# A change to a kernel

A Trainium2 kernel in raw Bass. Each change is traced through the code before it is run; then its result is given, and at the end why.

## The inputs

From the reference program:

~~~python
D_MODEL = 1024
BATCH = 1
SEQ = 512
DEPTH = 2
CTX_LEN = 256
GRID_W = 64
EPS = 1e-6
FOURIER_GROUPS = 4
FOURIER_GD = 64
FOURIER_W = FOURIER_GROUPS * FOURIER_GD
ATT_HEADS = 8
ATT_KV_HEADS = 2
ATT_GROUP = ATT_HEADS // ATT_KV_HEADS
HEAD_DIM = 64
ATT_W = ATT_HEADS * HEAD_DIM
ATT_KV_W = ATT_KV_HEADS * HEAD_DIM
HG_HEADS = 4
HG_DK = 64
HG_DV = 64
HG_W = HG_HEADS * HG_DK
MIX_W = FOURIER_W + ATT_W + HG_W
OFF_FOURIER = 0
OFF_Q = OFF_FOURIER + FOURIER_W
OFF_K = OFF_Q + ATT_W
OFF_V = OFF_K + ATT_KV_W
OFF_FF = OFF_V + ATT_KV_W
OFF_FB = OFF_FF + HG_W
OFF_I = OFF_FB + HG_W
OFF_HQ = OFF_I + HG_W
OFF_G = OFF_HQ + HG_W
PROJ_W = OFF_G + HG_W
D_FF = -(-8 * D_MODEL // (3 * 256)) * 256
ROPE_THETA = 10000.0
Q_BLOCK = 128
HG_CHUNK = 64
N_EVEN = (DEPTH + 1) // 2
N_ODD = DEPTH // 2
D_FF_2 = 2816
NORM_EPS = 1e-6
ATTN_HEADS = 8
ATTN_WIDTH = ATTN_HEADS * HEAD_DIM
ROT_DIM = HEAD_DIM // 4
ROPE_THETA_2 = 500000.0
MOBA_BLOCK = 256
MOBA_TOPK = 3
MOBA_Q_CHUNK = 32
def setup_inputs(seed=0):
    out = dict(first_inputs(seed))
    for name, value in second_inputs(seed + 1).items():
        if name != "x":
            out[name + "_2"] = value
    return out
def setup_inputs(seed=0):
    import zlib
    import numpy as np
    out = dict(_drawn_inputs(seed))
    spreads = {}
    factors = {'q_norm': 8.0,
     'k_norm': 8.0,
     'hg_norm': 4.688,
     'lru_gate_a_b_2': 39.458,
     'lru_gate_x_b_2': 8.0}
    for name, (base, spread) in spreads.items():
        noise = np.random.default_rng([zlib.crc32(name.encode()), seed]).standard_normal(out[name].shape)
        drawn = base * np.exp(spread * noise) if base else spread * noise
        out[name] = __import__('jax').numpy.asarray(drawn.astype(out[name].dtype))
    for name, factor in factors.items():
        out[name] = (out[name] * factor).astype(out[name].dtype)
    return out
~~~

## The kernel

This version passes the check below. Parts that the changes do not touch are left out, as marked.

~~~python
import numpy as np
import concourse.bass as bass
from concourse import mybir
F32 = mybir.dt.float32
F32R = mybir.dt.float32r
U8 = mybir.dt.uint8
ALU = mybir.AluOpType
ACT = mybir.ActivationFunctionType
AX_X = mybir.AxisListType.X
P = 128
D = 1024
NC = D // P
SEQ, CTX = 512, 256
TOK = SEQ + CTX
BANK = 512
DEPTH = 2
HD = 64
# ... lines 18 to 21 left out
MOD = 6 * NC
SH_A, SC_A, G_A, SH_F, SC_F, G_F = (NC * j for j in range(6))
# ... lines 24 to 30 left out
    at, n = {}, 0
# ... lines 32 to 36 left out
        at[name] = n
# ... lines 38 to 41 left out
    at, n = {}, 0
# ... lines 43 to 54 left out
FIRST, N_PANELS = panel_starts()
# ... lines 56 to 62 left out
def entered_stages():
    return {FIRST[name] for l in range(DEPTH) for name in (f"a{l}.up0", f"in{l}", f"b{l}.up0")}
def wide_starts():
    return entered_stages() | {FIRST[f"out{l}"] for l in range(DEPTH)}
def split_steps():
    at, n, wide = {}, 1, wide_starts()
    for i in range(N_PANELS):
        at[i] = []
# ... lines 71 to 77 left out
        if i == FIRST["out0"] - 1:
            at["mo"] = [n]
            n += 1
        assert n > i + 1 or i == N_PANELS - 1, i
# ... lines 82 to 88 stand in the diff
    def __init__(self, sem, by=1):
        self.sem, self.by, self.n, self.at, self.final = sem, by, 0, {}, False
    def up(self, instruction, *keys):
        instruction.then_inc(self.sem, self.by)
        self.n += self.by
        for key in keys:
            self.at[key] = self.n
    def mark(self, *keys):
        for key in keys:
            self.at[key] = self.n
    def __getitem__(self, key):
        if self.final:
            return self.sem, self.at[key]
        return self.sem, self.at.get(key, 1)
    def now(self):
        return self.sem, max(self.n, 1)
# ... lines 105 to 110 left out
def program(nc, xT, cvec, cols, panels, ada_panels, w_four, lru_gates, mats, rope1, rope2, dft_x, dft_c, masks,
            causal, head_mask, head_rows, out):
    def semaphore(name):
        return nc.semaphore(name).__enter__()
    block_summed = Signal(semaphore("block_summed"))
    matmul_done = Signal(semaphore("matmul_done"))
    panel_high = Signal(semaphore("panel_high"))
    panel_low = Signal(semaphore("panel_low"))
    scalar_wrote = Signal(semaphore("scalar_wrote"))
    vector_wrote = Signal(semaphore("vector_wrote"))
    gpsimd_wrote = Signal(semaphore("gpsimd_wrote"))
    panel_landed = [Signal(semaphore(f"panel_landed_{s}"), 16) for s in range(2)]
    start_landed = [Signal(semaphore(f"start_landed_{s}"), 16) for s in range(8)]
    ada_landed = [Signal(semaphore(f"ada_landed_{s}"), 16) for s in range(2)]
# ... lines 125 to 138 stand in the diff
        def __init__(self, at):
            self.at = at
        def take(self, name, shape, dt=F32):
# ... lines 142 to 146 left out
    X = keep.take("X", [P, NC, TOK])
    raw = keep.take("raw", [P, 2, PANEL])
    WH = [keep.take(f"WH{s}", [P, NC, 2 * P], F32R) for s in range(2)]
    WL = [keep.take(f"WL{s}", [P, NC, 2 * P], F32R) for s in range(2)]
    C = keep.take("C", [P, NCOL])
    M = keep.take("M", [P, mats.shape[1], P])
    mod = keep.take("mod", [P, DEPTH, MOD, 2])
    SQ = [keep.take(f"SQ{s}", [P, TOK]) for s in range(2)]
    SS = keep.take("SS", [P, TOK])
    RS = keep.take("RS", [P, TOK])
# ... lines 157 to 160 left out
    eps = keep.take("eps", [P, 1])
    one = keep.take("one", [P, 1])
    RC = keep.take("RC", [P, TOK // P])
    cv = keep.take("cv", [P, NC, 32])
    HM = keep.take("HM", [P, 4])
    sh = keep.take("sh", [P, NC, 32])
    shb = keep.take("shb", [P, 4])
    PS = nc.psum_tensor("PS", [P, 8, BANK], F32).__enter__()
    ONES, EYE, BO, RQ, D0, D1, R0, R1, R2, DC, DS = (M[:, j, :] for j in range(11))
    first = -(-keep.at // 256) * 256
    shelf = Shelf(first)
    ring_start = [shelf.take(f"ada_start{s}", [P, NC, 2 * P]) for s in range(6)]
    mix1 = []
# ... lines 174 to 221 left out
    def ffn_buffers(name, at, n, order=("XH", "XL", "HH", "HL")):
# ... lines 223 to 228 left out
    YS = [shelf.take(f"YS{s}", [P, SEQ]) for s in range(2)]
# ... lines 230 to 264 left out
    def emit(te, ac, ve, gp, sp):
        emptied = {}
        def bank(b, signal, *key):
            emptied[b] = (signal, key)
        def wait_bank(b):
            if b in emptied:
                signal, key = emptied[b]
                te.wait_ge(*signal[key])
# ... lines 273 to 281 left out
        def flat(a, n):
            return PS[:, a:a + 2, :].rearrange("p b n -> p (b n)")[:, 0:n]
        def sp_panels():
            for n in range(N_PANELS):
                if n == FIRST["wo0"] + 2:
                    sp_ada_panels()
# ... lines 288 to 293 stand in the diff
                if g >= 2:
                    sp.wait_ge(*T[("at0", "O", g - 2)])
                next_ada_landed[g % 2].up(sp.dma_start(mix1[0]["at_ada"][g % 2].rearrange("p k n -> p (k n)"),
                                                  ada_panels[MOD // 2 + g]), ("at0", g))
        def ac_split(n):
            s = slot_of(n)
            ac.wait_ge(*panel_landed[n % 2][n])
            if earlier_of(n) is not None:
                ac.wait_ge(*B[("panel", earlier_of(n))])
            H.up(ac.activation(WH[s].rearrange("p k n -> p (k n)"), raw[:, n % 2, :], ACT.Copy), n)
        def ve_split(n):
            s = slot_of(n)
            ve.wait_ge(*H[n])
            L.up(ve.tensor_tensor(WL[s].rearrange("p k n -> p (k n)"), raw[:, n % 2, :],
                                  WH[s].bitcast(F32).rearrange("p k n -> p (k n)"), ALU.subtract), n)
        def te_gemm(name, n, nk, XH, XL, ctx, ready, evac, beside=None, start=0):
            p0 = FIRST[name]
            for p in range(start, n):
                s = slot_of(p0 + p)
                te.wait_ge(*L[p0 + p])
                for j in range(2):
# ... lines 315 to 320 left out
                    for k in range(nk):
                        if m == 0:
                            ready(k)
                        for q, (w, x) in enumerate(((WH, XH), (WH, XL), (WL, XH))):
                            st, end = k == 0 and q == 0, k == nk - 1 and q == 2
                            lhsT = w[s][:, k, j * P:(j + 1) * P]
                            t = te.matmul(PS[:, j, :], lhsT, x[:, k, 0:SEQ], start=st, stop=end)
                            if ctx:
                                t = te.matmul(PS[:, 2 + j, 0:CTX], lhsT, x[:, k, SEQ:TOK], start=st, stop=end)
                    B.up(t, (name, m))
                    if j == 1:
                        B.mark(("panel", p0 + p))
# ... lines 333 to 338 stand in the diff
                s, j = slot_of(p0 + m // 2), m % 2
                for q, (w, x) in enumerate(((WH, XH), (WH, XL), (WL, XH))):
# ... lines 341 to 347 left out
            for k in range(NC):
# ... lines 349 to 351 left out
                for m in range(4):
                    if k == 0:
                        te.wait_ge(*L[p0 + m // 2])
# ... lines 355 to 358 left out
            for m in range(4, 2 * n):
                te.wait_ge(*L[p0 + m // 2])
# ... lines 361 to 367 left out
        def ac_gemm(name, n, evac, beside=None):
            for p in range(n):
                if FIRST[name] + p not in ENTERED:
                    for q in SPLITS[FIRST[name] + p]:
                        ac_split(q)
                for j in range(2):
                    if beside:
                        beside(p, j)
                    evac(2 * p + j, j)
                if beside:
                    beside(p, 2)
        def ve_gemm(name, n, evac, beside=None):
            for p in range(n):
                if FIRST[name] + p not in ENTERED:
                    for q in SPLITS[FIRST[name] + p]:
                        ve_split(q)
                for j in range(2):
                    if beside:
                        beside(p, j)
                    evac(2 * p + j, j)
                if beside:
                    beside(p, 2)
        def te_sum(name, c, ctx):
            if c == 0:
                wait_bank(6)
                wait_bank(7)
            te.wait_ge(*A[(name, "square", c)])
            for a, b, q in spans(ctx):
                t = te.matmul(PS[:, 6 + q, 0:b - a], ONES, SQ[c % 2][:, a:b], start=c == 0, stop=c == NC - 1)
            T.up(t, (name, "sum", c))
# ... lines 398 to 443 stand in the diff
                    ahead(c)
                if c >= 2:
                    if not shift and c % 2:
                        ve.wait_ge(*G[(name, "XL", c - 2)])
                for a, b, q in spans(ctx):
# ... lines 449 to 457 stand in the diff
                    for a, b, q in spans(ctx):
# ... lines 459 to 464 stand in the diff
            for c in range(NC):
                ac.wait_ge(*V[(name, "scaled", c)])
                if free:
                    free(c)
                for a, b, q in spans(ctx):
                    t = ac.activation(XH[:, c, a:b], SQ[c % 2][:, a:b], ACT.Identity,
                                      bias=shift(c, q) if shift else 0.0)
                A.up(t, (name, "XH", c))
        def te_normed(name, shift):
            return lambda k: te.wait_ge(*(V if shift or k % 2 == 0 else G)[(name, "XL", k)])
# ... lines 475 to 489 left out
        def te_raw(name, run, XH, XL, ctx, norm_ctx, evac):
            p0 = FIRST[run]
            s = slot_of(p0)
            def bias_parts():
                te.wait_ge(*A[(name, "shift")])
# ... lines 495 to 499 left out
                                      stop=i == 1 and k >= 4, skip_group_check=True)
                T.up(t, (name, "bias parts"))
# ... lines 502 to 510 stand in the diff
                s = slot_of(p0 + p)
                for k in range(NC):
                    ready(k)
                    for j in range(2):
                        if k == 0:
                            te.wait_ge(*L[p0 + p])
# ... lines 517 to 519 left out
                        for q, (w, x) in enumerate(((WH, XH), (WH, XL), (WL, XH))):
                            st, end = k == 0 and q == 0, k == NC - 1 and q == 2
# ... lines 522 to 525 left out
                        if k == NC - 1:
                            B.up(t, (run, 2 * p + j))
                            evac(2 * p + j, at + j)
                    if k == NC - 1:
                        B.mark(("panel", p0 + p))
                    else:
# ... lines 532 to 541 stand in the diff
            bias_parts()
            panel(0, 0, lambda k: te.wait_ge(*V[(name, "raw", k)]), raw_done)
            panel(1, 4, te_normed(name, True), lambda k, t: None)
# ... lines 545 to 564 stand in the diff
        def ve_halves(name, XH, XL, src, n, N):
            for c in range(n):
# ... lines 567 to 571 left out
        def gp_ada(name, into, signal, panel, back=None):
            if back:
                gp.wait_ge(*back)
            signal.up(gp.dma_start(into.rearrange("p k n -> p (k n)"), ada_panels[panel]), (name, panel))
        def te_ada_parts(name, panel, ring, landed, m):
            te.wait_ge(*landed[(name, panel)])
            wait_bank(4 + m % 2)
            for k in range(NC):
                g = slice(k % 4 * 32, k % 4 * 32 + 32)
                t = te.matmul(PS[g, 4 + m % 2, 0:2 * P], cv[:, k, :], ring[:, k, :], start=k < 4, stop=k >= 4,
                              skip_group_check=True)
            T.up(t, (name, "parts", panel))
        def te_ada_sum(name, panel, AD, m, by):
            te.wait_ge(*by[(name, "parts", panel)])
            wait_bank(6 + m % 2)
            for j in range(2):
                t = te.matmul(PS[:, 6 + m % 2, 2 * j:2 * j + 2], AD[m % 2][:, j * P:(j + 1) * P], HM[:, 2:4],
                              start=True, stop=True)
            T.up(t, (name, "ada", panel))
            bank(6 + m % 2, V, name, "mod", panel)
        def ac_ada_parts(name, panel, AD, m):
            ac.wait_ge(*T[(name, "parts", panel)])
            if (name, m % 2) in ada_use:
                ac.wait_ge(*T[(name, "ada", ada_use[name, m % 2])])
            ada_use[name, m % 2] = panel
            A.up(ac.activation(AD[m % 2][:], PS[:, 4 + m % 2, 0:2 * P], ACT.Copy), (name, "parts", panel))
        def ve_ada_parts(name, panel, AD, m):
            ve.wait_ge(*T[(name, "parts", panel)])
            if (name, m % 2) in ada_use:
                ve.wait_ge(*T[(name, "ada", ada_use[name, m % 2])])
            ada_use[name, m % 2] = panel
            V.up(ve.tensor_copy(AD[m % 2][:], PS[:, 4 + m % 2, 0:2 * P]), (name, "parts", panel))
        def ve_ada_bias(name, panel, m, n=2):
            ve.wait_ge(*T[(name, "ada", panel)])
            ve_ada_add(name, panel, panel, PS[:, 6 + m % 2, 0:4], n)
        def ve_ada_add(name, panel, key, sums, n):
            l, p = panel // (MOD // 2), panel % (MOD // 2)
            scales = SC_A <= 2 * p < SC_A + NC or SC_F <= 2 * p < SC_F + NC
            bias = col("b_ada", l * MOD + p * 2, 2).unsqueeze(2).broadcast_to([P, 2, n])
            V.up(ve.scalar_tensor_tensor(mod[:, l, p * 2:p * 2 + 2, 0:n],
                                         sums.rearrange("p (a b) -> p a b", a=2)[:, :, 0:n],
# ... lines 613 to 645 stand in the diff
                back = T[(name, "parts", start + m - 2)] if m >= 2 else slots_used[m] if slots_used else None
                gp_ada(name, b["ada"][m % 2], ada_landed[m % 2], start + m, back)
# ... lines 648 to 707 stand in the diff
            if l == 0:
                return [(0, UN // 2, True)]
# ... lines 710 to 715 left out
        def te_project(l):
            b = mix1[l]
            for at, to, ctx in project_spans(l):
                name = run_of(l, at)
                def evac(m, to, name=name, ctx=ctx, raw=l and at == 0):
                    bank(to, *((V, name, "raw", m) if raw and m < 2 else (A, name, "x", m)))
# ... lines 722 to 732 stand in the diff
                ac_enter1("wi1", run_of(1, 0), b["XH"], True, gain_of(l, SH_A))
            else:
                ac_normed("wi0", b["XH"], True, gain_of(l, SH_A))
            for at, to, ctx in project_spans(l):
                name = run_of(l, at)
                def evac(m, j, name=name, at=at):
                    first = l and at == 0
                    if first and m < 2:
                        return
# ... lines 742 to 754 stand in the diff
                    u = b["U"][:, 2 * at + m, :]
                    if l and at == 0 and m < 2:
                        ve.wait_ge(*B[(name, m)])
                        V.up(ve.tensor_tensor(u[:, 0:SEQ], PS[:, j, :], RS[:, 0:SEQ], ALU.mult), (name, "raw", m))
                        ve.wait_ge(*V.now())
                        V.up(ve.tensor_scalar(u[:, 0:SEQ], u[:, 0:SEQ], shb[:, 2 * m:2 * m + 1], None, ALU.add))
# ... lines 761 to 767 stand in the diff
            te.wait_ge(*A[(name, "hsq")])
            for a in range(0, N, BANK):
                wait_bank(to + a // BANK)
                t = te.matmul(PS[:, to + a // BANK, 0:min(N, a + BANK) - a], BO, SQ[sq][:, a:min(N, a + BANK)],
# ... lines 772 to 774 left out
        def ac_head_rsqrt(name, dst, N, to):
            ac.wait_ge(*T[(name, "hms")])
            A.up(ac.activation(dst[:, 0:N], flat(to, N), ACT.Ln, bias=eps[:]))
            ac.wait_ge(*A.now())
# ... lines 779 to 785 left out
        def ve_head_scale(name, dst, src, N, gain):
            ve.wait_ge(*V.now())
# ... lines 788 to 811 left out
        def ve_rotate_cos(name, dst, plain, cos, N):
            V.up(ve.tensor_tensor(SQ[1][:, 0:N], plain, cos[:, 0:N], ALU.mult), (name, "cos"))
            ve.wait_ge(*V.now())
# ... lines 815 to 827 left out
        def te_attend(name, b, tiles, Q, K, Vt, kv_ready, prep, panels=None):
            n = len(tiles)
            def beside(g):
                c, t = divmod(g, n)
                if prep and t < len(prep.parts) and c + 1 < 4:
                    prep.te(c + 1, t, 6 + g % 2)
            def scores(g):
                c, t = divmod(g, n)
                q0, k0, nk, dm = tiles[t]
                if t == 0:
                    te.wait_ge(*G[(name, c, "QR")])
# ... lines 839 to 915 left out
        def ac_attend(name, b, tiles, scale, other=None, panels=None):
            n = len(tiles)
            def beside(g, s):
                c, t = divmod(g, n)
                if other:
                    other(c, 2 * t + s)
            def exps(g, h):
# ... lines 923 to 928 left out
                A.up(ac.activation(b["PB"][h][:, 0:nk], flat(2 * h, nk), ACT.Exp, bias=b["nmax"][h][:],
                                   scale=scale(g // n, q0, h), accum_out=b["rsum"][g % 2][:, h:h + 1]), (name, "exp", g, h))
# ... lines 931 to 960 left out
        def ve_attend(name, b, tiles, dest, mask, scale, prep, other=None, panels=None):
            n = len(tiles)
            def beside(g, s):
                c, t = divmod(g, n)
                if other:
                    other(c, 2 * t + s)
                if prep and s and t < len(prep.parts) and c + 1 < 4:
                    prep.ve(c + 1, t, 6 + g % 2)
# ... lines 969 to 1533 left out
                        V.up(ve.tensor_copy(S[:, 1], new), (name, "S", d))
# ... lines 1535 to 1571 left out
        def ve_square_sum(name, key, u, n, first=False):
            ve.wait_ge(*A[key])
            if not first:
                ve.wait_ge(*V.now())
            V.up(ve.tensor_tensor(SS[:, 0:n], SS[:, 0:n], SQ[u][:, 0:n], ALU.add), (name, "SS"), key + ("added",))
# ... lines 1577 to 1582 left out
        def te_out1(l):
            b, name, ctx = mix1[l], f"wo{l}", l == 0
            fence(te, f"hg{l}")
            def evac(m, j):
                bank(j, V, name, "x", m)
                if ctx:
                    bank(2 + j, V, name, "x", m)
            te_gemm(name, 4, NC, b["XHo"], b["XLo"], ctx, te_halves(name), evac)
        def ac_out1(l):
# ... lines 1592 to 1594 left out
            def evac(m, j):
                ac.wait_ge(*V[(name, "x", m)])
                if m >= 2:
                    ac.wait_ge(*V[(name, "square", m - 2, "added")])
                A.up(ac.activation(SQ[j][:, 0:n], X[:, m, 0:n], ACT.Square), (name, "square", m))
                ac_raw(f"ff{l}", ffn[f"ff{l}"]["XH"], m, l == 0, gain_of(l, SC_F))
            ac_shift(f"ff{l}", l, SH_F, l == 0)
            ac_gemm(name, 4, evac)
        def ve_out1(l):
# ... lines 1604 to 1607 left out
            def evac(m, j):
                ve_add_to_x(name, l, G_A, m, j, l == 0)
                ve_square_sum(f"ff{l}", (name, "square", m), j, n)
                ve_raw(f"ff{l}", ffn[f"ff{l}"]["XH"], ffn[f"ff{l}"]["XL"], m, l == 0, gain_of(l, SC_F))
# ... lines 1612 to 1634 left out
        def ac_ffn1(l):
# ... lines 1636 to 1639 left out
            for g, nk in enumerate(GROUPS):
                up, down = f"{name}.up{g}", f"{name}.down{g}"
                def evac_up(m, j):
                    c = m // 2
                    if j == 0:
                        raw = g == 0 and m == 0
                        ac.wait_ge(*(V[(up, "gated")] if raw else B[(up, m)]))
# ... lines 1647 to 1657 left out
                def evac_down(m, j):
                    if g == len(GROUPS) - 1:
                        ac.wait_ge(*V[(down, "x", m)])
                        if m >= 2:
                            ac.wait_ge(*V[(down, "square", m - 2, "added")])
# ... lines 1663 to 1669 left out
        def ve_ffn1(l):
# ... lines 1671 to 1674 left out
            for g, nk in enumerate(GROUPS):
# ... lines 1676 to 1680 left out
                def evac_up(m, j):
                    c, raw = m // 2, g == 0 and m < 2
                    if raw:
                        ve.wait_ge(*B[(up, m)])
                        ve.wait_ge(*V[(name, "XL", NC - 1)])
                        times_root(SQ[0] if j else b["GA"], j, (up, "up" if j else "gated"))
                    if j == 1:
                        ve.wait_ge(*B[(up, m)])
# ... lines 1689 to 1710 left out
        RN = YS[0]
        def te_enter(before):
            te_stats(before, False, False)
        def entering(name):
            return SPLITS[FIRST[name if name in FIRST else f"{name}.up0"]]
        def ac_enter(name, before, ended_stage, XH, g):
            ac_stats(before, False, False)
            fence(ac, ended_stage)
            for c in range(NC):
                ac.wait_ge(*V[(name, "x", c)])
                A.up(ac.activation(XH[:, c, :], X[:, c, 0:SEQ], ACT.Identity, scale=col("pre", g * NC + c)),
                     (name, "XH", c))
# ... lines 1723 to 1729 stand in the diff
            ve.wait_ge(*V.now())
            ve.wait_ge(*A[(before, "RS")])
# ... lines 1732 to 1767 left out
        def ac_square_sum(name, m, src):
            if m >= 3:
                ac.wait_ge(*V[(name, "square", m - 2, "added")])
# ... lines 1771 to 1809 left out
        def ve_ffn2(name, before, ended_stage, g3, start, x):
# ... lines 1811 to 1813 left out
            ve.wait_ge(*A[(name, "RS")])
            for g, nk in enumerate(GROUPS):
                up, down = f"{name}.up{g}", f"{name}.down{g}"
                def gated(c):
                    ve.wait_ge(*B[(up, 2 * c)])
# ... lines 1819 to 1833 left out
                        V.up(ve.tensor_tensor(SQ[c][:, 0:SEQ], PS[:, place(2 * c + 1), :], RN[:], ALU.mult), (up, "up", c))
# ... lines 1835 to 1878 left out
        def te_in2(l):
            b, name = mix2[l], f"in{l}"
            te_enter(f"a{l}.y")
            def evac(m, to):
                bank(to, V, name, "u", m)
# ... lines 1884 to 1894 left out
            def evac(m, j):
                ve.wait_ge(*B[(name, m)])
                V.up(ve.tensor_tensor(b["U"][:, chunk_of(l, m), :], PS[:, place(m), :], RN[:], ALU.mult), (name, "u", m))
                if l and m >= 2 * NC:
                    ve_short_conv(b, name, m - 2 * NC, b["y"][j])
# ... lines 1900 to 1990 left out
                V.up(ve.tensor_scalar(b["sp"][:], b["sp"][:], 1.0, None, ALU.add), ("lru", "1+e"))
# ... lines 1992 to 1994 left out
                V.up(ve.tensor_tensor(b["sp"][:], b["sp"][:], b["sq"][:], ALU.add))
                ve.wait_ge(*V.now())
                V.up(ve.tensor_scalar(b["sp"][:], b["sp"][:], -8.0, None, ALU.mult), ("lru", "sp"))
# ... lines 1998 to 2002 left out
                V.up(ve.tensor_scalar(r, r, b["sp"][:, c:c + 1], None, ALU.mult))
# ... lines 2004 to 2083 left out
        def te_out2(l):
            b, name = mix2[l], f"out{l}"
            def evac(m, to):
                bank(to, A, name, "square", m)
            te_wide(name, 4, b["XHr"], b["XLr"], te_halves(name), evac)
        def ac_out2(l, before):
# ... lines 2090 to 2093 left out
            def evac(m, j):
                ac.wait_ge(*B[(name, m)])
                A.up(ac.activation(b["U"][:, 8 + m, :], PS[:, place(m), :], ACT.Copy), (name, "u", m))
                ac_square_sum(name, m, PS[:, place(m), :])
# ... lines 2098 to 2108 left out
        def ac_end():
            ac_stats("b1.y", False, False)
            for c in range(NC):
                ac.wait_ge(*V[("end", "x", c)])
                out_landed.up(ac.dma_start(out[:, c, :], X[:, c, 0:SEQ]), "out")
        def ve_end():
            ve_stats("b1.y", False)
            ve.wait_ge(*V.now())
            ve.wait_ge(*A[("b1.y", "RS")])
# ... lines 2118 to 2126 left out
        def sync_program():
            sp_start()
            sp_panels()
            sp.wait_ge(*out_landed["out"])
# ... lines 2131 to 2154 left out
        def tensor_program():
# ... lines 2156 to 2171 left out
            for l in range(DEPTH):
# ... lines 2173 to 2180 left out
                ended(f"out{l}", B, T)
                te_ffn2(f"b{l}", f"out{l}")
                ended(f"b{l}", B, T)
# ... lines 2184 to 2190 stand in the diff
                    fence(ac, "ff0")
                ac_project(l)
                ended(f"wi{l}", A)
# ... lines 2194 to 2213 left out
                ended(f"out{l}", A)
                ac_ffn2(f"b{l}", f"out{l}", f"out{l}", 3 * l + 2)
                ended(f"b{l}", A)
# ... lines 2217 to 2223 stand in the diff
                    fence(ve, "ff0")
                ve_project(l)
                ended(f"wi{l}", V)
# ... lines 2227 to 2315 left out
        for part in range(2):
# ... lines 2317 to 2344 left out
    both = np.concatenate([gate.reshape(D, DFF // P, P), up.reshape(D, DFF // P, P)], 2).reshape(D, 2 * DFF)
    both = column_panels(both)
    out, at = [], 0
# ... lines 2348 to 2351 left out
def lay_out(a):
    a = {k: np.asarray(v) for k, v in a.items()}
    x = np.concatenate([a["x"][0], a["ctx"][0]], 0)
    xT = np.ascontiguousarray(x.T.reshape(NC, P, TOK).transpose(1, 0, 2))
# ... lines 2356 to 2364 left out
    parts = []
# ... lines 2366 to 2378 left out
    ada = np.concatenate([column_panels(a["w_ada"][l]) for l in range(DEPTH)], 0)
# ... lines 2380 to 2385 left out
    return dict(xT=xT, cvec=cvec, cols=np.ascontiguousarray(cols), panels=panels, ada_panels=ada, w_four=w_four,
                lru_gates=gates, **tables())
# ... lines 2388 to 2399 left out
~~~

## The check

Each version is built for the chip and then run in the instruction-level simulator with its race detector on. The run must end, and the outputs must be finite and agree with the reference within bounds. A version can fail by a data race, a semaphore race, a deadlock, NaN or inf, wrong values, a read of memory that it has not written, or a refusal by the build. The simulator fills memory that was never written with NaN and refuses most reads of bytes that still belong to an earlier tile.

## Change 1, to the kernel above

~~~diff
--- before.py
+++ after.py
@@ -82,7 +82,7 @@
         assert i + 1 not in wide or n > i + 2, i
     return at
 SPLITS = split_steps()
-ENTERED = entered_stages() | {FIRST["ff0.up0"], FIRST["wi1"], FIRST["ff1.up0"]}
+ENTERED = entered_stages() | {0} | {FIRST[name] + p for name in ("ff0.up0", "wi1", "ff1.up0") for p in range(2)}
 def place(m):
     return {4: 4, 5: 7}.get(m, m if m < 4 else m % 2)
 class Signal:
@@ -125,14 +125,14 @@
     next_ada_landed = [Signal(semaphore(f"next_ada_landed_{s}"), 16) for s in range(2)]
     const_landed = Signal(semaphore("const_landed"), 16)
     cvec_landed = Signal(semaphore("cvec_landed"), 16)
-    x_landed = Signal(semaphore("x_landed"), 16)
+    x_landed = [Signal(semaphore(f"x_landed_{i}"), 16) for i in range(4)]
     table_landed = Signal(semaphore("table_landed"), 16)
     heads_landed = Signal(semaphore("heads_landed"), 16)
     out_landed = Signal(semaphore("out_landed"), 16)
     B, T, H, L, A, V, G = (block_summed, matmul_done, panel_high, panel_low, scalar_wrote, vector_wrote,
                            gpsimd_wrote)
-    signals = [B, T, H, L, A, V, G, const_landed, cvec_landed, x_landed, table_landed, heads_landed, out_landed]
-    signals += panel_landed + start_landed + ada_landed + next_ada_landed
+    signals = [B, T, H, L, A, V, G, const_landed, cvec_landed, table_landed, heads_landed, out_landed]
+    signals += x_landed + panel_landed + start_landed + ada_landed + next_ada_landed
     arena = nc.sbuf_tensor("arena", [P, 219 * 256], F32).__enter__()
     base = 4352
     class Shelf:
@@ -288,6 +288,8 @@
                 if n >= 2:
                     sp.wait_ge(*L[n - 2])
                 panel_landed[n % 2].up(sp.dma_start(raw[:, n % 2, :], panels[n]), n)
+                if n == 0:
+                    sp_x()
         def sp_ada_panels():
             fence(sp, "fo0")
             for g in range(MOD // 2):
@@ -333,6 +335,25 @@
                     evac(m, j)
                 if beside:
                     beside(p, 2)
+        def te_first(name, XH, XL, ready, beside, evac):
+            p0 = FIRST[name]
+            for k in range(NC):
+                beside(k)
+                ready(k)
+                for j in range(2):
+                    if k == 0:
+                        te.wait_ge(*L[p0])
+                        wait_bank(j)
+                        wait_bank(2 + j)
+                    for q, (w, x) in enumerate(((WH, XH), (WH, XL), (WL, XH))):
+                        st, end = k == 0 and q == 0, k == NC - 1 and q == 2
+                        lhsT = w[0][:, k, j * P:(j + 1) * P]
+                        te.matmul(PS[:, j, :], lhsT, x[:, k, 0:SEQ], start=st, stop=end)
+                        t = te.matmul(PS[:, 2 + j, 0:CTX], lhsT, x[:, k, SEQ:TOK], start=st, stop=end)
+                    if k == NC - 1:
+                        B.up(t, (name, j))
+                        evac(j, j)
+            B.mark(("panel", p0))
         def te_wide(name, n, XH, XL, ready, evac, beside=None, root=None):
             p0 = FIRST[name]
             def step(m, k):
@@ -398,46 +419,46 @@
         def te_stats(name, ctx, summed):
             te_root(name, ctx, summed)
             te_spread_root(name, ctx, summed)
-        def te_root(name, ctx, summed=False):
+        def te_root(name, ctx, summed=False, to=5):
             if summed:
                 te.wait_ge(*A[(name, "SS")])
             else:
                 te.wait_ge(*V[(name, "SS")])
-            wait_bank(5)
+            wait_bank(to)
             for j in range((TOK if ctx else SEQ) // P):
-                t = te.matmul(PS[:, 5, j:j + 1], SS[:, j * P:(j + 1) * P], one[:], start=True, stop=True)
+                t = te.matmul(PS[:, to, j:j + 1], SS[:, j * P:(j + 1) * P], one[:], start=True, stop=True)
             T.up(t, (name, "part"))
-            bank(5, A, name, "root")
-        def te_spread_root(name, ctx, summed=False):
+            bank(to, A, name, "root")
+        def te_spread_root(name, ctx, summed=False, to=6):
             if not summed:
-                wait_bank(6)
+                wait_bank(to)
                 if ctx:
-                    wait_bank(7)
+                    wait_bank(to + 1)
             te.wait_ge(*V[(name, "inv")])
             for j in range((TOK if ctx else SEQ) // P):
-                t = te.matmul(PS[:, 6 + j // 4, (j % 4) * P:(j % 4 + 1) * P], RC[:, j:j + 1].broadcast_to([P, P]), EYE,
+                t = te.matmul(PS[:, to + j // 4, (j % 4) * P:(j % 4 + 1) * P], RC[:, j:j + 1].broadcast_to([P, P]), EYE,
                               start=True, stop=True)
             T.up(t, (name, "bc"))
-            bank(6, A, name, "RS")
+            bank(to, A, name, "RS")
             if ctx:
-                bank(7, A, name, "RS")
-        def ac_stats(name, ctx, summed, into=RS, between=()):
+                bank(to + 1, A, name, "RS")
+        def ac_stats(name, ctx, summed, into=RS, part=5, bc=6, between=()):
             n = TOK if ctx else SEQ
             if summed:
                 ac.wait_ge(*T[(name, "sum", NC - 1)])
                 A.up(ac.activation(SS[:, 0:n], flat(6, n), ACT.Copy), (name, "SS"))
             ac.wait_ge(*T[(name, "part")])
-            A.up(ac.activation(RC[:, 0:n // P], PS[:, 5, 0:n // P], ACT.Sqrt, bias=eps[:],
+            A.up(ac.activation(RC[:, 0:n // P], PS[:, part, 0:n // P], ACT.Sqrt, bias=eps[:],
                                scale=1.0 / P if summed else 1.0 / D), (name, "root"))
             for q in between:
                 ac_split(q)
             ac.wait_ge(*T[(name, "bc")])
-            A.up(ac.activation(into[:, 0:n], flat(6, n), ACT.Copy), (name, "RS"))
+            A.up(ac.activation(into[:, 0:n], flat(bc, n), ACT.Copy), (name, "RS"))
         def ve_stats(name, ctx):
             n = (TOK if ctx else SEQ) // P
             ve.wait_ge(*A[(name, "root")])
             V.up(ve.reciprocal(RC[:, 0:n], RC[:, 0:n]), (name, "inv"))
-        def ve_normed(name, XH, XL, ctx, gain, shift, ahead=None):
+        def ve_normed(name, XH, XL, ctx, gain, shift, ahead=None, after=None):
             ve.wait_ge(*A[(name, "RS")])
             def scale(c):
                 if ahead:
@@ -449,9 +470,10 @@
                     t = ve.scalar_tensor_tensor(SQ[c % 2][:, a:b], X[:, c, a:b], gain(c, q), RS[:, a:b],
                                                 ALU.mult, ALU.mult)
                 V.up(t, (name, "scaled", c))
+            late = (4, 6) if ahead else ()
             scale(0)
             for c in range(NC):
-                if c + 1 < NC:
+                if c + 1 < NC and c + 1 not in late:
                     scale(c + 1)
                 if shift or c % 2 == 0:
                     ve.wait_ge(*A[(name, "XH", c)])
@@ -459,6 +481,10 @@
                         t = ve.scalar_tensor_tensor(XL[:, c, a:b], SQ[c % 2][:, a:b], shift(c, q) if shift else 0.0,
                                                     XH[:, c, a:b].bitcast(F32), ALU.add, ALU.subtract)
                     V.up(t, (name, "XL", c))
+                    if after:
+                        after(c)
+                    if c + 1 in late:
+                        scale(c + 1)
                     if c + 2 < NC:
                         ve.wait_ge(*V.now())
         def ac_normed(name, XH, ctx, shift, free=None):
@@ -502,9 +528,8 @@
                 bank(4, A, name, "bias parts")
             def bias_sum():
                 te.wait_ge(*A[(name, "bias parts")])
-                wait_bank(5)
                 for j in range(2):
-                    t = te.matmul(PS[:, 5, 2 * j:2 * j + 2], RS[:, j * P:(j + 1) * P], HM[:, 2:4], start=True, stop=True)
+                    t = te.matmul(PS[:, 5, P + 2 * j:P + 2 * j + 2], RS[:, j * P:(j + 1) * P], HM[:, 2:4], start=True, stop=True)
                 T.up(t, (name, "bias"))
                 bank(5, V, name, "bias")
             def panel(p, at, ready, done):
@@ -532,10 +557,9 @@
                         done(k, t)
             def raw_done(k, t):
                 T.up(t, (name, "raw", k))
-                if k == 0:
-                    bias_sum()
                 if k == 1:
                     te_root(name, norm_ctx)
+                    bias_sum()
                 if k == (2 if ctx else 3):
                     te_spread_root(name, norm_ctx)
             te.wait_ge(*L[p0])
@@ -545,20 +569,22 @@
         def ac_enter1(name, run, XH, norm_ctx, shift):
             ac.wait_ge(*T[(name, "bias parts")])
             A.up(ac.activation(RS[:, 0:2 * P], PS[:, 4, 0:2 * P], ACT.Copy), (name, "bias parts"))
-            for q in SPLITS[FIRST[run]]:
-                ac_split(q)
-            ac_stats(name, norm_ctx, False)
+            ac_stats(name, norm_ctx, False, between=SPLITS[FIRST[run]])
             def free(c):
                 ac.wait_ge(*(T[(name, "raw", c)] if c < NC - 1 else B[(run, 1)]))
             ac_normed(name, XH, norm_ctx, shift, free)
+            for q in SPLITS[FIRST[run] + 1]:
+                ac_split(q)
         def ve_enter1(name, run, XH, XL, norm_ctx, gain, shift):
+            ve_stats(name, norm_ctx)
             ve.wait_ge(*T[(name, "bias")])
-            V.up(ve.tensor_copy(shb[:], PS[:, 5, 0:4]), (name, "bias"))
-            ve_stats(name, norm_ctx)
+            V.up(ve.tensor_copy(shb[:], PS[:, 5, P:P + 4]), (name, "bias"))
             for q in SPLITS[FIRST[run]]:
                 ve_split(q)
             V.up(ve.memset(SS[:, 0:TOK if norm_ctx else SEQ], 0.0))
             ve_normed(name, XH, XL, norm_ctx, gain, shift)
+            for q in SPLITS[FIRST[run] + 1]:
+                ve_split(q)
         def ac_halves(name, XH, src, n, N):
             for c in range(n):
                 A.up(ac.activation(XH[:, c, 0:N], src(c)[:, 0:N], ACT.Copy), (name, "XH", c))
@@ -613,33 +639,35 @@
                                          1.0 if scales else 0.0, bias, ALU.add, ALU.add),
                  (name, "mod", key), (name, "mods"))
         ada_use = {}
-        plans = {2: ("P0", "S0 P1", "S1 P2", "S2 P3", "S3")}
-        def ada_steps(start, rounds, p, j):
-            x = 2 * (p % 2) + j
-            if (j == 2 and x != 4) or p // 2 >= 4:
+        def ada_steps(p, j):
+            x = 2 * p + j - 2
+            if p == 0 or j == 2:
                 return []
-            return [(what[0], int(what[1]), start + (p // 2) * 2 * rounds + int(what[1]))
-                    for what in plans[rounds][x].split()]
-        def te_ada(name, b, start, rounds):
+            if x == 0:
+                return [("P", 0), ("P", 1)]
+            if x == 1:
+                return [("S", 0), ("S", 1), ("P", 2)]
+            return [("S", x)] + ([("P", x + 1)] if x + 1 < MOD // 2 - NC else [])
+        def te_ada(name, b):
             def beside(p, j):
-                for what, m, panel in ada_steps(start, rounds, p, j):
+                for what, m in ada_steps(p, j):
                     if what == "P":
-                        te_ada_parts(name, panel, b["ada"][m % 2], ada_landed[m % 2], m)
-                        bank(4 + m % 2, A, name, "parts", panel)
+                        te_ada_parts(name, NC + m, b["ada"][m % 2], ada_landed[m % 2], m)
+                        bank(4 + m % 2, A, name, "parts", NC + m)
                     else:
-                        te_ada_sum(name, panel, b["AD"], m, A)
+                        te_ada_sum(name, NC + m, b["AD"], m, A)
             return beside
-        def ac_ada(name, b, start, rounds):
+        def ac_ada(name, b):
             def beside(p, j):
-                for what, m, panel in ada_steps(start, rounds, p, j):
+                for what, m in ada_steps(p, j):
                     if what == "P":
-                        ac_ada_parts(name, panel, b["AD"], m)
+                        ac_ada_parts(name, NC + m, b["AD"], m)
             return beside
-        def ve_ada(name, start, rounds, n=2):
+        def ve_ada(name):
             def beside(p, j):
-                for what, m, panel in ada_steps(start, rounds, p, j):
+                for what, m in ada_steps(p, j):
                     if what == "S":
-                        ve_ada_bias(name, panel, m, n)
+                        ve_ada_bias(name, NC + m, m)
             return beside
         def gp_ada_all(name, b, start, n, slots_used):
             for m in range(n):
@@ -648,60 +676,103 @@
         START = [0, 4, 1, 5, 2, 6, 3, 7]
         def sp_start():
             cvec_landed.up(sp.dma_start(cv[:], cvec))
-            x_landed.up(sp.dma_start(X[:, :, :], xT))
+        def sp_x():
+            for i in range(4):
+                x_landed[i].up(sp.dma_start(X[:, 2 * i:2 * i + 2, :], xT[:, 2 * i:2 * i + 2, :]))
         def gp_start():
             const_landed.up(gp.dma_start(C[:], cols))
             const_landed.up(gp.dma_start(M[:], mats))
             const_landed.up(gp.dma_start(HM[:], head_mask), "all")
+            gp.wait_ge(*x_landed[0].now())
             for s, panel in enumerate(START):
                 gp_ada("st", ring_start[s], start_landed[s], panel)
         def ac_start():
             ac.wait_ge(*cvec_landed.now())
             A.up(ac.activation(cv[:], cv[:], ACT.Silu), "cv")
+            ac_split(0)
             ac.wait_ge(*A["cv"])
             A.up(ac.activation(sh[:], cv[:], ACT.Copy, scale=0.0))
-            ac.wait_ge(*x_landed.now())
             ac.wait_ge(*V["consts"])
             for c in range(NC):
-                if c >= 2:
-                    ac.wait_ge(*T[("wi0", "sum", c - 2)])
-                A.up(ac.activation(SQ[c % 2][:, 0:TOK], X[:, c, :], ACT.Square), ("wi0", "square", c))
-            ac_stats("wi0", True, True)
+                if c % 2 == 0:
+                    ac.wait_ge(*x_landed[c // 2].now())
+                if c >= 3:
+                    ac.wait_ge(*V[("wi0", "square", c - 2, "added")])
+                A.up(ac.activation((SQ[c % 2] if c else SS)[:], X[:, c, :], ACT.Square), ("wi0", "square", c))
+            ac_stats("wi0", True, False, RS, 0, 2, SPLITS[0])
         def ve_start():
             ve.memset(eps[:], EPS)
             V.up(ve.memset(one[:], 1.0), "consts")
+            ve_split(0)
+            for c in range(1, NC):
+                ve_square_sum("wi0", ("wi0", "square", c), c % 2, TOK, c == 1)
+            ve_stats("wi0", True)
+            ve_start_copy(0)
+            ve_start_copy(1)
             ve.wait_ge(*const_landed["all"])
-            for s in range(2):
-                ve_ada_parts("st", START[s], mix1[0]["AD"], s)
-            ve_stats("wi0", True)
-        def ve_start_chunks(c):
+            ve_start_bias(0)
+            ve_start_bias(1)
+            for q in SPLITS[0]:
+                ve_split(q)
+            ve_start_copy(2)
+            ve_start_copy(3)
+            ve_start_bias(2)
+            ve_start_bias(3)
+        def ve_start_copy(s):
+            ve_ada_parts("st", START[s], mix1[0]["AD"], s)
+        def ve_start_bias(s):
+            ve_ada_bias("st", START[s], s)
+        def ve_start_scale(c):
+            if c == 4:
+                ve_start_bias(5)
+            if c == 6:
+                ve_start_bias(7)
             if c % 2 == 0:
-                for s in (c, c + 1):
-                    ve_ada_bias("st", START[s], s)
-                for s in (c + 2, c + 3):
-                    if s < NC:
-                        ve_ada_parts("st", START[s], mix1[0]["AD"], s)
-                ve.wait_ge(*V.now())
+                ve.wait_ge(*V[("st", "mods")])
+        def ve_start_split(c):
+            if c == 1:
+                ve_start_copy(4)
+            if c == 2:
+                ve_start_copy(5)
+                ve_start_bias(4)
+            if c == 3:
+                ve_start_copy(6)
+            if c == 4:
+                ve_start_copy(7)
+                ve_start_bias(6)
+        def te_start_parts(s):
+            te_ada_parts("st", START[s], ring_start[s], start_landed[s], s)
+            bank(4 + s % 2, V, "st", "parts", START[s])
+        def te_start_sum(s):
+            te_ada_sum("st", START[s], mix1[0]["AD"], s, V)
         def te_start():
+            te.wait_ge(*V["consts"])
+            te_root("wi0", True, False, 0)
+            te.wait_ge(*A["cv"])
+            te_start_parts(0)
+            te_start_parts(1)
             te.wait_ge(*const_landed["all"])
-            te.wait_ge(*V["consts"])
-            for c in range(NC):
-                te_sum("wi0", c, True)
-            bank(6, A, "wi0", "SS")
-            bank(7, A, "wi0", "SS")
-            te.wait_ge(*A["cv"])
-            def parts(s):
-                te_ada_parts("st", START[s], ring_start[s], start_landed[s], s)
-                bank(4 + s % 2, V, "st", "parts", START[s])
-            parts(0)
-            parts(1)
-            te_stats("wi0", True, True)
-            for s in range(NC):
-                te_ada_sum("st", START[s], mix1[0]["AD"], s, V)
-                if s % 2:
-                    for x in (s + 1, s + 2):
-                        if x < NC:
-                            parts(x)
+            te_start_sum(0)
+            te_start_sum(1)
+            te_start_parts(2)
+            te_spread_root("wi0", True, False, 2)
+            te_start_parts(3)
+            te_start_sum(2)
+            te_start_sum(3)
+        def te_start_chunk(k):
+            if k == 1:
+                te_start_parts(4)
+            if k == 2:
+                te_start_parts(5)
+                te_start_sum(4)
+            if k == 3:
+                te_start_sum(5)
+                te_start_parts(6)
+            if k == 4:
+                te_start_parts(7)
+                te_start_sum(6)
+            if k == 5:
+                te_start_sum(7)
         def gain_of(l, j):
             return lambda c, q: mod[:, l, j + c, q:q + 1]
         def project_spans(l):
@@ -722,11 +793,12 @@
                     if ctx:
                         bank(2 + to, V, name, "c", m)
                 ready = te_normed(f"wi{l}", True) if at == 0 else (lambda k: None)
-                start = 2 if l and at == 0 else 0
-                if start:
+                if l == 0:
+                    te_first(name, b["XH"], b["XL"], ready, te_start_chunk, evac)
+                elif at == 0:
                     te_raw("wi1", name, b["XH"], b["XL"], False, True, evac)
                 te_gemm(name, to - at, NC, b["XH"], b["XL"], ctx, ready, evac,
-                        te_ada("wi0", b, 8, 2) if l == 0 else None, start)
+                        te_ada("wi0", b) if l == 0 else None, (2 if l else 1) if at == 0 else 0)
         def ac_project(l):
             b = mix1[l]
             if l:
@@ -742,13 +814,14 @@
                     ac.wait_ge(*B[(name, m)])
                     A.up(ac.activation(b["U"][:, 2 * at + m, 0:SEQ], PS[:, 4 + j if first and m < 4 else j, :], ACT.Copy),
                          (name, "x", m))
-                ac_gemm(name, to - at, evac, ac_ada("wi0", b, 8, 2) if l == 0 else None)
+                ac_gemm(name, to - at, evac, ac_ada("wi0", b) if l == 0 else None)
         def ve_project(l):
             b = mix1[l]
             if l:
                 ve_enter1("wi1", run_of(1, 0), b["XH"], b["XL"], True, gain_of(l, SC_A), gain_of(l, SH_A))
             else:
-                ve_normed("wi0", b["XH"], b["XL"], True, gain_of(l, SC_A), gain_of(l, SH_A), ve_start_chunks)
+                ve_normed("wi0", b["XH"], b["XL"], True, gain_of(l, SC_A), gain_of(l, SH_A),
+                          ve_start_scale, ve_start_split)
             for at, to, ctx in project_spans(l):
                 name = run_of(l, at)
                 def evac(m, j, name=name, at=at, ctx=ctx):
@@ -761,7 +834,7 @@
                     if ctx:
                         ve.wait_ge(*B[(name, m)])
                         V.up(ve.tensor_copy(b["U"][:, 2 * at + m, SEQ:TOK], PS[:, 2 + j, 0:CTX]), (name, "c", m))
-                ve_gemm(name, to - at, evac, ve_ada("wi0", 8, 2) if l == 0 else None)
+                ve_gemm(name, to - at, evac, ve_ada("wi0") if l == 0 else None)
         def ac_head_square(name, src, N):
             A.up(ac.activation(SQ[0][:, 0:N], src, ACT.Square), (name, "hsq"))
         def te_head_mean(name, N, sq=0, to=6):
@@ -1723,7 +1796,7 @@
                 if c >= 3:
                     ac.wait_ge(*V[(name, "square", c - 2, "added")])
                 A.up(ac.activation((SQ[c % 2] if c else SS)[:, 0:SEQ], X[:, c, 0:SEQ], ACT.Square), (name, "square", c))
-            ac_stats(name, False, False, RN, entering(name))
+            ac_stats(name, False, False, RN, between=entering(name))
         def ve_enter(name, before, ended_stage, XH, XL, g, start, x):
             ve_stats(before, False)
             fence(ve, ended_stage)
@@ -2184,7 +2257,6 @@
             te_end()
         def scalar_program():
             ac_start()
-            ac_split(0)
             ended("st", A)
             for l in range(DEPTH):
                 if l:
@@ -2217,7 +2289,6 @@
             ac_end()
         def vector_program():
             ve_start()
-            ve_split(0)
             ended("st", V)
             for l in range(DEPTH):
                 if l:
~~~

### Trace

1. The diff, in order.
- `ENTERED` gains panel 0 and the second panels of ff0.up0, wi1 and ff1.up0.
- `x_landed` becomes four semaphores. `sp_x` issues four X DMAs after panel 0.
- `te_first` is new: panel 0, k outermost, banks 0 to 3.
- `te_root`, `te_spread_root` and `ac_stats` take bank numbers.
- `ve_normed` gains `late` and `after`.
- `bias_sum` loses `wait_bank(5)`, moves to columns P..P+3 of bank 5, and now follows `te_root`.
- `ac_enter1` and `ve_enter1` are reordered and take over the splits of the second panel.
- `ada_steps` is rewritten. The start code is rebuilt. `ve_split(0)` and `ac_split(0)` move.

2. X loads. `sp_x` covers chunks 0-1, 2-3, 4-5 and 6-7, one semaphore and one DMA each, so 16 means all landed. The scalar engine waits on `x_landed[c // 2]` at even c. `gp.wait_ge(*x_landed[0].now())` guards only issue time. SP waits on no compute before panel 2, so no cycle arises. Vector reads of X come after `A[(name, "RS")]`, which follows all the squares. Closed.

3. Sum of squares. c=0 writes SS, c=1 SQ[1], c=2 SQ[0]. c=3 rewrites SQ[1] after `("wi0","square",1,"added")`. Vector's c=1 waits for a scalar count that includes c=0. c=7 gives the last `("wi0","SS")`, on which `te_root` waits. The scale becomes 1/D on a sum over 128 partitions of eight chunks, or 1024 terms, which is right.

4. Start order. TensorE: root (bank 0), parts 0 and 1 (banks 4, 5), sums 0 and 1 (6, 7), parts 2, spread root (2, 3), parts 3, sums 2 and 3. Vector: inv, copies 0 and 1, biases 0 and 1, splits, copies 2 and 3, biases 2 and 3. Copy 2 waits for ada sum 0, already issued. Scalar splits `SPLITS[0]` between root and bc. The body of `split_steps` is left out; n starts at 1, so panel 1 is the one that the printed lines show. `EYE`, `HM` and C follow `const_landed["all"]`. `te_first` waits on bank 0 (root) and on banks 2 and 3 (RS). No cycle is found.

5. Late scaling: can Vector and TensorE block each other?
- c=1: copy 4 needs parts 4, issued at k=1 after the k=0 matmuls, which need XL 0.
- c=2: copy 5 and bias 4 need the k=2 work, issued before `ready(2)`.
- c=3: copy 6 needs sum 5 and parts 6 at k=3. Then `scale(4)` does bias 5. Panels 2 and 6 are s=4 and s=5, so chunks 4 and 5 are complete.
- c=4: copy 7 and bias 6.
- c=5: `scale(6)` needs sum 7, issued at k=5, which is free after XL 4.

XL 4 reads SQ[0] after `ve.wait_ge(*V.now())` in c=3. XL 7 is covered through `A XH 7`. `("st","mods")` is waited on after each bias, before the scale. Closed.

6. Ada steps. x = 2p + j - 2. p=1 gives x=0 (P0, P1) and x=1 (S0, S1, P2). A middle trip, p=4, j=0, gives x=6 (S6, P7). The last, p=8, j=1, gives x=15 (S15 only). PROJ_W of 2304 is 18 chunks, nine panels, so all 16 ada panels are done. Scalar's first write of AD waits for parts of panel 8, which TensorE completes after sum 7, since matmuls complete in program order. Closed.

7. Splits of the second panel. `ac_enter1` ends with `SPLITS[FIRST[run] + 1]`. Such a split may wait for `B[("panel", p0)]`, marked at the end of `panel(0, ...)`, which needs only raw data. `ac_gemm` and `ve_gemm` skip the same panels through `ENTERED`. The calls for the ff stages are left out; only the wi1 calls are seen. No double split or missing split is visible.

8. Buffers in the entry. `bias_sum` reads RS. Scalar rewrites RS after `T (name,"bc")`, which TensorE issues later. `ve_enter1` clears SS after `ve_stats`, which waits for the root and hence for the matmuls on SS. Both close.

9. Bank 5 in `te_raw`. At k=1 TensorE runs `te_root(name, norm_ctx)`: matmuls into `PS[:, 5, j:j + 1]`, increment `(name,"part")`, then `bank(5, A, name, "root")`. Next comes `bias_sum`, whose only wait is `A[(name,"bias parts")]`. Scalar raised that before `ac_stats`. It writes `PS[:, 5, P + 2 * j:P + 2 * j + 2]`, all 128 partitions. Scalar, once `part` is up, runs Sqrt on `PS[:, part, 0:n // P]` with part=5. Does anything order these two? The bias matmuls wait for no `root`, and the Sqrt waits for `part`, not `bias`. The removed `wait_bank(5)` was the line that would have waited for `A root`. So they are unordered on one bank and the same four quadrants.

10. Do disjoint columns save it? Columns 0..5 and 128..131 share no bytes, and `start=True` clears only written-bits, so values survive. But the Trainium skill's PSUM page says that a TensorE write and a ScalarE read in one bank and quadrant collide at disjoint columns too, with wrong data for the reader, and that PSUM must be guarded by bank. It is a bank conflict, present at each `te_raw` entry.

11. The later users of bank 5. Vector's copy of P..P+3 waits for `T bias` and comes after `ve_stats`, hence after `A root`. `bank(5, V, name, "bias")` therefore protects `panel(1, 4, ...)`, if its left-out lines wait on the bank as the rest do. Only the pair in step 9 is open.

12. Weighing. The start section, though largest, closes at each point. The unordered ScalarE read and TensorE write of bank 5 exists on every schedule. It fails if the detector works by bank; a detector that goes by bytes alone would let it through with right values. The forecast is a PSUM bank conflict, reported as a data race, with real doubt.

Verdict before the run: it fails with a data race (chance of passing: 45 in 100).

### Result

The version failed with a data race.

~~~text
PsumBankConflict: PSUM bank conflict (core 0): Activation READ(PS) and the earlier PE WRITE(PS) both use PSUM bank 5, partitions 0-31, and nothing orders them: the earlier instruction is PE instruction #2954 and engine Activation is only synchronized with PE instructions through #2952.
Prior Instruction I-4959 :  PE Matmult out=[dt.float32@PS_set+2690:[[4096, 128], [1, 2]]] in=[dt.float32@HM_70_set+2:[[4, 128], [1, 2]], dt.float32@RS_61_set+128:[[768, 128], [1, 128]]] start_tensor_calc=True stop_tensor_calc=True tile_size=(128, 128) tile_position=(0, 0)  update:S[matmul_done]++1
Current Instruction I-22270 : ACT Activation wait:S[matmul_done]>=305 out=[dt.float32@RC_68_set:[[6, 128], [1, 6]]] in=[dt.float32@PS_set+2560:[[4096, 128], [1, 6]], dt.float32@eps_66_set:[[1, 128], [1, 1]], 0.0009765625, 0] func=ActivationFunctionType.Sqrt  update:S[scalar_wrote]++1
~~~

## Trying a fix

Step 9 found it. PE #2953 and #2954 are the two `bias_sum` matmuls, the latter at PS+2690, column 130 of bank 5; Activation is ordered only through #2952, the last root matmul. Restoring `wait_bank(5)` orders them after `A root` and keeps the new sequence.

~~~diff
--- before.py
+++ after.py
@@ -529,4 +529,5 @@
             def bias_sum():
                 te.wait_ge(*A[(name, "bias parts")])
+                wait_bank(5)
                 for j in range(2):
                     t = te.matmul(PS[:, 5, P + 2 * j:P + 2 * j + 2], RS[:, j * P:(j + 1) * P], HM[:, 2:4], start=True, stop=True)
~~~

`te_root` has just registered `A root` for bank 5, so the bias matmuls now follow the Sqrt. The Sqrt needs only `part`, already issued, and `ve_stats` needs only `A root`, so no cycle arises. Vector's copy keeps its wait for `T bias`. The remaining risk is a second fault in the later entries or in the moved splits, some of whose lines are left out; the traced order there looks sound. Chance of passing: 87 in 100.

The patched version passed the check.

The run confirms the cure in the simulator; the patched version was not run on a chip. `wait_bank(5)` makes the bias matmuls follow the scalar Sqrt, so a real order is supplied. It gives up their overlap with the Sqrt, and the `k == 2` matmuls queue behind that wait. Calling `bias_sum` just before `te_spread_root`, with the wait kept, is another place, not tried. The left-out lines feared in the forecast showed no second fault.

## Why change 1 failed

The deciding rule is that engines must be ordered per PSUM bank and quadrant. It is in the message and in the Trainium skill's PSUM page, which gives a TensorE write against a ScalarE read colliding at disjoint columns. Before the change, `bias_sum` ran at `k == 0` with its own `wait_bank(5)`, and `te_root` then waited for Vector's `bias` copy.

On a chip, overlap of the two would do harm; this kernel was not run there.

The trace in hindsight. The forecast was right. Step 9 decided it, and step 10's ground, bank and quadrant rather than bytes, held. One clause of step 7 is false: the mark at the end of `panel(0, ...)` needs more than raw data, since `raw_done` also runs `te_root`, `bias_sum` and `te_spread_root`, which wait for `SS`, `bias parts` and `inv`. Its finding stands, because the scalar and vector programs produce these before the splits of the second panel. The result settles the doubt in step 12 about "a detector that goes by bytes alone": the message refuses columns 130 and 131 against 0 to 5. The start section (steps 2 to 6) and the moved splits (step 7) also stand in the patched version, which supports their closure in the simulator. Step 4 rested on the left-out body of `split_steps`, step 7 on unseen ff calls, and step 11 on the left-out waits of `panel`.

To carry over. When a change reorders two TensorE writers of one PSUM bank or drops a bank wait, list every read or write of that bank by another engine in the same quadrants, and find the wait that orders each one with the TensorE writes; moving to other columns of the same bank gives no protection.
